# A change to a kernel

A Trainium2 kernel in raw Bass. Each change is traced through the code before it is run; then its result is given, and at the end why.

## The inputs

From the reference program:

~~~python
D_MODEL = 1024
BATCH = 1
SEQ = 256
DEPTH = 1
N_META = 16
BLOCK = 128
WINDOW = 128
ATTN_PAD = BLOCK - N_META
ATTN_WIDTH = D_MODEL // 2
HEAD_DIM = 64
N_Q_HEADS = ATTN_WIDTH // HEAD_DIM
N_KV_HEADS = 2
GQA = N_Q_HEADS // N_KV_HEADS
KV_WIDTH = N_KV_HEADS * HEAD_DIM
SSM_WIDTH = D_MODEL - ATTN_WIDTH
SSM_CH = 16
SSM_GROUPS = SSM_WIDTH // SSM_CH
SSM_STATE = 64
DT_MIN = 0.001
DT_MAX = 0.1
IN_WIDTH = ATTN_WIDTH + 2 * KV_WIDTH + SSM_WIDTH
PEER_HEADS = 8
PEER_N_KEYS = 128
PEER_EXPERTS = PEER_N_KEYS * PEER_N_KEYS
PEER_TOPK = 16
PEER_DK = 256
PEER_HALF = PEER_DK // 2
PEER_CHUNK = 256
NORM_EPS = 1e-6
MASK_VALUE = -1e30
DEPTH_2 = 2
A_HEADS = D_MODEL // (2 * HEAD_DIM)
B_HEADS = D_MODEL // (4 * HEAD_DIM)
C_HEADS = D_MODEL // (2 * HEAD_DIM)
D_HEADS = D_MODEL // (2 * HEAD_DIM)
D_KV_HEADS = D_HEADS // 4
A_W = A_HEADS * HEAD_DIM
B_W = B_HEADS * 2 * HEAD_DIM
C_W = C_HEADS * HEAD_DIM
D_W = D_HEADS * HEAD_DIM
D_KV_W = D_KV_HEADS * HEAD_DIM
MOBA_TOPK = 3
def setup_inputs(seed=0):
    out = dict(first_inputs(seed))
    for name, value in second_inputs(seed + 1).items():
        if name != "x":
            out[name + "_2"] = value
    return out
def setup_inputs(seed=0):
    import zlib
    import numpy as np
    out = dict(_drawn_inputs(seed))
    spreads = {}
    factors = {'q_norm_g': 3.518,
     'k_norm_g': 3.047,
     'attn_sinks': 38.056,
     'ssm_a_re': 8.0,
     'ssm_glu_b': 5.324,
     'attn_out_g': 3.241,
     'ssm_out_g': 3.164,
     'norm2_g': 3.062,
     'qkn_e_2': 6.618,
     'lam_e_2': 3.998,
     'subln_e_2': 4.211,
     'ln_o_2': 3.708,
     'qkn_o_2': 8.0,
     'phi_pe_2': 7.138}
    for name, (base, spread) in spreads.items():
        noise = np.random.default_rng([zlib.crc32(name.encode()), seed]).standard_normal(out[name].shape)
        drawn = base * np.exp(spread * noise) if base else spread * noise
        out[name] = jnp.asarray(drawn.astype(out[name].dtype))
    for name, factor in factors.items():
        out[name] = (out[name] * factor).astype(out[name].dtype)
    return out
~~~

## The kernel

This version passes the check below. Parts that the changes do not touch are left out, as marked.

~~~python
from contextlib import ExitStack
import numpy as np
import concourse.bass as bass
from concourse import mybir
ALU = mybir.AluOpType
ACT = mybir.ActivationFunctionType
AX = mybir.AxisListType
F32 = mybir.dt.float32
U32 = mybir.dt.uint32
P = 128
D = 1024
KT = D // P
SEQ = 256
QT = SEQ // P
META = 16
TOK = META + SEQ
DH = 64
# ... lines 18 to 27 left out
SPAN = META + P
PH = 8
NKEY = 128
TOPK = 16
# ... lines 32 to 60 left out
class Weights:
# ... lines 62 to 64 left out
        self.dram = dram
        self.next = 0
        self.done_with = {}
    def free(self, i, sem, value):
        self.done_with[i] = (sem, value)
# ... lines 70 to 79 left out
    def wait(self, pe, i):
        pe.wait_ge(self.loaded[i % RING], 16 * (i // RING + 1))
    def at(self, i, k, a, b):
        return self.ring[:, i % RING, k, a:b]
class Signal:
    def __init__(self, sem):
        self.sem, self.total = sem, 0
# ... lines 87 to 89 left out
    def add(self, n=1):
        self.of.total += n
        return self.of.sem, n
    def at(self, n):
        return self.of.sem, self.base + n
class Chain:
    def __init__(self, eng, sem):
        self.eng, self.sem, self.n = eng, sem, 0
    def step(self, ins):
        self.mark(ins)
        self.wait()
    def mark(self, ins):
        self.n += 1
        ins.then_inc(*self.sem.add())
    def wait(self, behind=0):
        if self.n > behind:
            self.eng.wait_ge(*self.sem.at(self.n - behind))
def bc(ap, n):
    return ap.unsqueeze(2).to_broadcast([ap.shape[0], ap.shape[1], n])
def bm(ap, n):
    return ap.unsqueeze(1).to_broadcast([ap.shape[0], n, ap.shape[1]])
class Room:
    def __init__(self, nc, at, end):
        self.nc, self.start, self.at, self.end = nc, at, at, end
    def sb(self, name, shape, dt=F32):
        size = -(-int(np.prod(shape[1:])) * 4 // 32) * 32
        assert self.at + size <= self.end, (name, self.at + size - self.end)
        a = self.nc.alloc_sbuf_tensor_at(name, shape, dt, offset=self.at)
        self.at += size
        return a
class Tensors:
    def __init__(self, nc, core):
        self.nc, self.core, self.signals = nc, core, {}
        self.pe, self.dve, self.act, self.pool, self.sp = nc.tensor, nc.vector, nc.scalar, nc.gpsimd, nc.sync
    def sem(self, name):
        if name not in self.signals:
            self.signals[name] = Signal(self.core.enter_context(self.nc.semaphore(name)))
        return Span(self.signals[name])
    def col(self, name):
        return self.cols[:, slice(*COLS[name])]
    def row(self, name):
        return self.rows[:, slice(*ROWS[name])]
class Stage:
    def __init__(self, t, name):
        self.t, self.name = t, name
    def sb(self, name, shape, dt=F32):
        return self.t.room.sb(f"{self.name}_{name}", shape, dt)
    def sem(self, name):
        return self.t.sem(name)
# ... lines 139 to 142 left out
        self.t.room.at = self.mark
def steps(*programs):
    live = list(programs)
    while live:
        live = [p for p in live if next(p, live) is not live]
        yield
def beside(main, other, per):
    owed = 0.0
    for _ in main:
        owed += per
        while owed >= 1.0:
            next(other, None)
            owed -= 1.0
        yield
def one_by_one(*stages):
    for stage in stages:
        yield from stage()
def paced(*stages):
    for stage, rate in stages:
        lane, owed, live = stage(), 0.0, True
        while live:
            owed += rate
            while owed >= 1.0 and live:
                owed -= 1.0
                live = next(lane, lane) is not lane
            yield
def run(lane):
# ... lines 170 to 299 stand in the diff
            t.w.free(1, *summed.at(1))
# ... lines 301 to 307 stand in the diff
        if T == 1:
            t.w.free(2, *summed.at(2))
# ... lines 310 to 327 stand in the diff
def head_norm1(t, T):
    squared, rooted, normed, turned, placed = (
        t.sem(x) for x in ("h_squared", "h_rooted", "h_normed", "h_turned", "h_placed"))
    hd = lambda a: a.rearrange("p (h d) -> p h d", d=DH)
    n = 2 if T == 0 else 1
    def act():
        t.act.wait_ge(*t.qkv_ready[T])
        t.act.activation(t.hsq[:, 0:512], t.qn[:, T, :], ACT.Square)
        t.act.activation(t.hsq[:, 512:640], t.kv[:, T, 0:P], ACT.Square).then_inc(*squared.add())
        if T == 0:
            t.act.activation(t.hsqm[:, :], t.kvm[:, 0:P], ACT.Square).then_inc(*squared.add())
        yield
        t.act.wait_ge(*normed.at(1))
        t.act.activation(t.hrt[:, 0:10], t.hss[:, 0:10], ACT.Sqrt, bias=t.col("eps"),
                         scale=1.0 / DH).then_inc(*rooted.add())
        if T == 0:
            t.act.wait_ge(*normed.at(2))
            t.act.activation(t.hrt[0:META, 10:12], t.hss[0:META, 10:12], ACT.Sqrt, bias=t.col("eps")[0:META],
                             scale=1.0 / DH).then_inc(*rooted.add())
        yield
    def dve():
        yield
        t.dve.wait_ge(*squared.at(1))
        t.dve.tensor_reduce(t.hss[:, 0:10], hd(t.hsq[:, :]), AX.X, ALU.add).then_inc(*normed.add())
        if T == 0:
            t.dve.wait_ge(*squared.at(2))
            t.dve.tensor_reduce(t.hss[0:META, 10:12], hd(t.hsqm[:, :]), AX.X, ALU.add).then_inc(*normed.add())
        yield
        t.dve.wait_ge(*rooted.at(n))
# ... lines 357 to 359 left out
        t.dch.wait()
        t.dve.tensor_tensor(hd(t.qx[:, :]), hd(t.qn[:, T, :]), bc(t.hrs[:, 0:8], DH), ALU.mult).then_inc(*normed.add())
        for x in range(2):
            ins = t.dve.tensor_tensor(t.kx[:, :, x, :], hd(t.kv[:, T, 0:P]), bc(t.hrs[:, 8:10], DH), ALU.mult)
        ins.then_inc(*normed.add())
        if T == 0:
            for x in range(2):
                ins = t.dve.tensor_tensor(t.kxm[:, :, x, :], hd(t.kvm[:, 0:P]), bc(t.hrs[0:META, 10:12], DH), ALU.mult)
            ins.then_inc(*normed.add())
# ... lines 369 to 371 left out
        t.dve.tensor_scalar(t.QTt[:, T, :, :], t.PS[2][:, :].rearrange("p (a m) -> p a m", a=4), t.col("qn"), -0.125,
                            ALU.mult, ALU.mult).then_inc(*placed.add())
# ... lines 374 to 376 left out
        if T == 0:
            t.dve.tensor_scalar(t.KTt[:, :, SEQ:],
                                t.PS[3][:, 2 * P:2 * P + 2 * META].rearrange("p (g m) -> p g m", g=2),
                                t.col("kn"), None, ALU.mult).then_inc(*placed.add())
        t.heads_ready[T] = placed.at(3 if T == 0 else 2)
        yield
    def pe():
# ... lines 384 to 390 stand in the diff
        for a in range(4):
            ins = t.pe.transpose(t.PS[2][:, a * P:(a + 1) * P], t.qx[:, a * P:(a + 1) * P], t.ident[:, :])
        ins.then_inc(*turned.add())
        t.pe.wait_ge(*normed.at(n + 2))
        for g in range(2):
            ins = t.pe.transpose(t.PS[3][:, g * P:(g + 1) * P], t.kx[:, g].rearrange("p x d -> p (x d)"), t.ident[:, :])
        if T == 0:
            t.pe.wait_ge(*normed.at(n + 3))
            for g in range(2):
                ins = t.pe.transpose(t.PS[3][:, 2 * P + g * META:2 * P + (g + 1) * META],
                                     t.kxm[:, g].rearrange("p x d -> p (x d)"), t.ident[0:META, 0:META])
        ins.then_inc(*turned.add())
        yield
    return steps(act(), dve(), pe())
def attention1(t, T):
    scored, least, expd, sunk, turned, placed, mixed, written = (
        t.sem(x) for x in ("a_scored", "a_least", "a_expd", "a_sunk", "a_turned", "a_placed", "a_mixed", "a_written"))
# ... lines 408 to 410 left out
    bias = t.window[:, P:] if T == 0 else t.window[:, :]
# ... lines 412 to 414 left out
    def pe():
        t.pe.wait_ge(*t.heads_ready[T])
        t.pe.wait_ge(*t.qkv_ready[1])
# ... lines 418 to 437 left out
        def mix(h):
# ... lines 439 to 446 left out
            ins.then_inc(*mixed.add())
# ... lines 448 to 480 left out
    def act():
        for i in range(NU + 5):
            if 4 <= i <= NU + 3:
                h = i - 4
                t.act.wait_ge(*turned.at(h + 1))
                if h >= 2:
                    t.act.wait_ge(*mixed.at(h - 1))
                n = T + 1
                t.act.activation(t.apt[:, h % 2, 0:n, :], t.PS[2][:, 0:n * P].rearrange("p (n m) -> p n m", m=P),
                                 ACT.Copy)
                t.act.activation(t.apt[0:META, h % 2, n, :], t.PS[2][0:META, n * P:(n + 1) * P],
                                 ACT.Copy).then_inc(*placed.add())
            if 1 <= i <= NU:
                h = i - 1
                t.act.wait_ge(*least.at(h + 1))
                if h >= R:
                    t.act.wait_ge(*turned.at(h - R + 1))
                t.act.activation(t.ap[:, h % R, 0:width], t.as_[:, h % R, 0:width], ACT.Exp, bias=t.amn[:, h:h + 1],
                                 scale=-1.0, accum_out=t.aden[:, h:h + 1]).then_inc(*expd.add())
            if i == NU + 2:
                t.act.wait_ge(*sunk.at(1))
                t.act.activation(t.adsk[:, :], t.adsk[:, :], ACT.Exp).then_inc(*sunk.add())
            yield
    return steps(pe(), dve(), act())
def mix_attention(t, T):
    rooted, turned, placed, summed, added = (
        t.sem(x) for x in ("m_rooted", "m_turned", "m_placed", "m_summed", "m_added"))
    f = load_of("w_out", T)
    banks = (t.PS[3], t.PS[2])
    def pe():
        t.pe.wait_ge(*t.attn_ready[T])
        t.pe.wait_ge(*t.heads_ready[1])
        for a in range(4):
            ins = t.pe.transpose(t.PS[2][:, a * P:(a + 1) * P], t.attn[T][:, a * P:(a + 1) * P], t.ident[:, :])
        ins.then_inc(*turned.add())
        yield
        yield
        for c in range(2):
            t.pe.wait_ge(*placed.at(1))
            t.w.wait(t.pe, f + c)
            for k in range(4):
                ins = t.pe.matmul(banks[c][:, :], t.mT[:, k, :], t.w.at(f + c, k, 0, 512), start=k == 0, stop=k == 3)
            ins.then_inc(*summed.add())
            yield
    def act():
        t.act.wait_ge(*t.attn_ready[T])
        t.ach.step(t.act.activation(t.zs[:, :, :].rearrange("p a m -> p (a m)"), t.attn[T][:, :], ACT.Square,
                                    accum_out=t.ssq[:, 3:4]))
        t.act.activation(t.root[:, 3:4], t.ssq[:, 3:4], ACT.Sqrt, bias=t.col("eps"),
                         scale=1.0 / 512).then_inc(*rooted.add())
        yield
    def dve():
        yield
        t.dve.wait_ge(*turned.at(1))
        t.dve.tensor_tensor(t.mT[:, :, :], t.PS[2][:, :].rearrange("p (a m) -> p a m", a=4),
                            bc(t.col("mix")[:, 0:4], P), ALU.mult).then_inc(*placed.add())
        t.dve.wait_ge(*rooted.at(1))
        t.dch.step(t.dve.reciprocal(t.rstd[:, 3:4], t.root[:, 3:4]))
        yield
        yield
        for c in range(2):
            t.dve.wait_ge(*summed.at(c + 1))
            t.dve.scalar_tensor_tensor(t.X[:, T, c * 512:(c + 1) * 512], banks[c][:, :], t.rstd[:, 3:4],
                                       t.X[:, T, c * 512:(c + 1) * 512], ALU.mult, ALU.add).then_inc(*added.add())
            yield
        t.half_added[T] = added.at(2)
    return steps(pe(), act(), dve())
def tables(t):
# ... lines 549 to 551 left out
    dts, turns, sines, folded = (t.sem(x) for x in ("t_dts", "t_turns", "t_sines", "t_folded"))
    W = SPAN + 1
    def act():
        t.act.activation(dt_, t.col("logdt"), ACT.Exp).then_inc(*dts.add())
        t.act.wait_ge(*turns.at(1))
        t.act.activation(mag, u1, ACT.Exp).then_inc(*dts.add())
        yield
        t.act.wait_ge(*turns.at(2))
        t.act.activation(SIN[:, :, :], SIN[:, :, :], ACT.Sin, scale=6.283185).then_inc(*sines.add())
        t.act.activation(COS[:, :, :], COS[:, :, :], ACT.Sin, bias=t.col("halfpi"),
                         scale=-6.283185).then_inc(*sines.add())
        t.sines = sines.at(2)
        yield
    def dve():
# ... lines 566 to 606 left out
        for a in range(4):
            ins = t.dve.tensor_scalar(t.diagd[:, a, :], t.ident[:, :], t.col("ssm_d")[:, a:a + 1], None, ALU.mult)
        ins.then_inc(*folded.add())
        t.folded = folded.at(1)
        yield
    return steps(act(), dve())
def ssm(t, T):
# ... lines 614 to 621 stand in the diff
    COS, SIN, rT = t.COS, t.SIN, t.r2
# ... lines 623 to 629 stand in the diff
        def drive(j):
            r = 32 * (j % 4)
            if j >= 2:
                t.pe.wait_ge(*rotated.at(j - 1))
            for x, b in ((0, t.br), (1, t.bi)):
                ins = t.pe.matmul(drive_b[j % 2][:, x * W:(x + 1) * W], b[r:r + 32, j // 4, :],
                                  t.uT[r:r + 32, j // 4, c0:c0 + W], start=True, stop=True)
            ins.then_inc(*driven.add())
        def out(j):
            a, r = divmod(j, 4)
            if j == 0:
                t.pe.wait_ge(*t.folded)
# ... lines 642 to 654 stand in the diff
            yield
# ... lines 656 to 670 stand in the diff
        if T == 1:
            t.dve.wait_ge(*t.state_ready)
            t.dve.wait_ge(*t.scores_ready[0])
        def rotate(j):
            t.dve.wait_ge(*driven.at(j + 1))
            p = drive_b[j % 2][:, 0:2 * W].rearrange("p (x m) -> p x m", x=2)
            t.dch.mark(t.dve.tensor_tensor(a4, p, bm(COS[:, j, 0:W], 2), ALU.mult))
            t.dve.tensor_tensor(b4, p, bm(SIN[:, j, 0:W], 2), ALU.mult).then_inc(*rotated.add())
# ... lines 679 to 686 left out
        def add(j):
            t.dch.wait()
            t.dve.wait_ge(*rotated.at(j + 1))
            t.dve.wait_ge(*scanned.at(j))
            t.dch.mark(t.dve.tensor_tensor(v2[:, 0, :], a4[:, 0, :], b4[:, 1, :], ALU.add))
            t.dch.mark(t.dve.tensor_tensor(v2[:, 1, :], a4[:, 1, :], b4[:, 0, :], ALU.subtract))
        def turn_back(j):
# ... lines 694 to 699 left out
            ins.then_inc(*back.add())
        for j in range(ST + 1):
# ... lines 702 to 711 left out
            t.dch.wait()
            yield
        for _ in range(4):
# ... lines 715 to 720 left out
        t.dve.tensor_tensor(t.zs[:, :, :], t.zT[:, :, :], t.sg[:, :, :], ALU.mult).then_inc(*closed.add())
        t.mixed_ready[T] = closed.at(2)
        yield
    def pool():
        if T == 1:
            return
        for j in range(ST + 1):
            yield
            if j >= 1:
                t.pool.wait_ge(*scanned.at(j))
                t.pool.tensor_copy(t.last[:, :, j - 1], rT[:, (j - 1) % 2, :, W - 1]).then_inc(*kept.add())
# ... lines 732 to 738 left out
        t.pch.wait()
# ... lines 740 to 743 left out
    def act():
        for j in range(ST + 2):
            yield
            yield
            if j >= 5 and (j - 5) % 4 == 0:
                a = (j - 5) // 4
# ... lines 750 to 758 stand in the diff
    return steps(pe(), dve(), pool(), act())
def close_mixer(t, T):
    squared, summed, rooted, added, turned, placed, normed = (
        t.sem(x) for x in ("c_squared", "c_summed", "c_rooted", "c_added", "c_turned", "c_placed", "c_normed"))
    f = load_of("w_out", T)
    one = t.col("one")
    def pe():
        t.pe.wait_ge(*t.mixed_ready[T])
        for c in range(2):
            t.w.wait(t.pe, f + c)
            for k in range(4):
                ins = t.pe.matmul(t.PS[4 + c][:, :], t.mT[:, k, :], t.w.at(f + c, 4 + k, 0, 512), start=k == 0,
                                  stop=k == 3)
# ... lines 772 to 782 stand in the diff
                ins = t.pe.transpose(t.PS[6 + h][:, k * P:(k + 1) * P],
                                     t.X[:, T, (4 * h + k) * P:(4 * h + k + 1) * P], t.ident[:, :])
            ins.then_inc(*turned.add())
            yield
    def act():
# ... lines 788 to 797 stand in the diff
        t.act.activation(t.root[:, 5:6], t.ssq[:, 5:6], ACT.Sqrt, bias=t.col("eps"),
# ... lines 799 to 805 stand in the diff
        t.dch.step(t.dve.reciprocal(t.rstd[:, 4:5], t.root[:, 4:5]))
        for c in range(2):
            t.dve.wait_ge(*summed.at(c + 1))
# ... lines 809 to 819 stand in the diff
        t.dve.reciprocal(t.rstd[:, 5 + T:6 + T], t.root[:, 5:6]).then_inc(*normed.add())
        t.dve.wait_ge(*normed.at(1))
        t.dve.scalar_tensor_tensor(t.HN[:, T, :], t.X[:, T, :], t.rstd[:, 5 + T:6 + T], t.row("norm2"), ALU.mult,
                                   ALU.mult).then_inc(*normed.add())
        t.rstd_ready[T], t.tokens_normed[T] = normed.at(1), normed.at(2)
        yield
    return steps(pe(), act(), dve())
def query(t, T):
    queried, qcopied, turned, placed, scored, kept = (
        t.sem(x) for x in ("q_queried", "q_copied", "q_turned", "q_placed", "q_scored", "q_kept"))
    f = load_of("w_query", T)
    NC = PH // 2
    def pe():
        t.pe.wait_ge(*t.x_turned[T])
        def project(i):
            t.w.wait(t.pe, f + i)
# ... lines 836 to 869 left out
    def act():
# ... lines 871 to 874 left out
        for i in range(NC):
# ... lines 876 to 878 left out
            t.act.activation(t.qs[:, :], t.PS[4 + i % 2][:, :], ACT.Copy,
                             scale=t.rstd[:, 5 + T:6 + T]).then_inc(*qcopied.add())
# ... lines 881 to 885 left out
            t.act.activation(t.qT[:, :, :], t.PS[6][:, :].rearrange("p (x m) -> p x m", x=4),
                             ACT.Copy).then_inc(*placed.add())
# ... lines 888 to 891 left out
            t.act.activation(t.S[:, 4 * i:4 * i + 4, :], t.PS[7][:, :].rearrange("p (x m) -> p x m", x=4),
                             ACT.Copy).then_inc(*kept.add())
# ... lines 894 to 897 left out
class Peer:
    NI, RD, G = QT * PH, 3, 2
    def __init__(self, t, room, rows, slots):
        NI = self.NI
        self.t, self.rows, self.slots = t, rows, slots
# ... lines 903 to 911 left out
        self.expd, self.dotted, self.geld, self.acted, self.diagd, self.spent, self.total = (
            t.sem(x) for x in ("expd", "dotted", "geld", "acted", "diagd", "spent", "total"))
# ... lines 914 to 926 left out
        T, h = divmod(it, PH)
# ... lines 928 to 965 left out
    def scale(self, m):
# ... lines 967 to 999 left out
    def weigh(self, it):
        act = self.t.act
        act.wait_ge(*self.chosen.at(it + 1))
        act.activation(self.ex[:, it, :], self.sc[:, it % 2, :], ACT.Exp, bias=self.nm[:, it:it + 1],
                       accum_out=self.den[:, it:it + 1]).then_inc(*self.expd.add())
    def scalar(self):
        t = self.t
        N = self.NI * TOPK
        for n in range(N + 1):
# ... lines 1009 to 1011 left out
            if n and n % self.G == 0:
                m = n // self.G - 1
                t.act.wait_ge(*self.acted.at(m + 1))
                for d in range(self.G * m, self.G * m + self.G):
                    if d >= self.RD:
                        t.act.wait_ge(*self.spent.at(d - self.RD + 1))
                    t.act.activation(self.diag[:, d % self.RD, :], t.ident[:, :], ACT.Copy,
                                     scale=self.A[:, d // TOPK, d % TOPK:d % TOPK + 1]).then_inc(*self.diagd.add())
# ... lines 1020 to 1056 left out
def norm_transpose(nc, core, name, t, src, gain, groups, weights, meta=None, first=None):
    G = max(groups, 1)
# ... lines 1059 to 1062 left out
    NP = len(parts)
    with Stage(t, name) as s:
# ... lines 1065 to 1067 left out
        rstd = s.sb("rstd", [P, NP * G])
        xn = s.sb("xn", [P, NP, D]) if groups else None
        summed, mean, root, normed, turned, placed, vchain, achain = (
            s.sem(x) for x in ("summed", "mean", "root", "normed", "turned", "placed", "vchain", "achain"))
        with nc.Block(no_gpsimd_drain=True) as block:
# ... lines 1073 to 1076 left out
            def _(act):
                if groups:
                    ch = Chain(act, achain)
                    for a, rows, _, i in parts:
                        if first is not None:
                            act.wait_ge(first[i], 16)
                        for g in range(G):
                            ch.step(act.activation(sq[0:rows, 0:w], a[:, g * w:(g + 1) * w], ACT.Square,
                                                   accum_out=ss[0:rows, i * G + g:i * G + g + 1]))
# ... lines 1086 to 1090 left out
            def _(dve):
                ch = Chain(dve, vchain)
                def place(n):
                    a, rows, c0, i = parts[n]
# ... lines 1095 to 1138 left out
        for a, _ in groups:
            self.offs.append(self.offs[-1] + a.shape[1])
        self.sq = s.sb("h_sq", [P, 2, 8, DH])
        self.ss, self.rt, self.rstd = (s.sb(x, [P, self.offs[-1]]) for x in ("h_ss", "h_rt", "h_rstd"))
        self.squared, self.mean, self.root = s.sem("h_squared"), s.sem("h_mean"), s.sem("h_root")
        self.steps = s.sem("h_steps")
# ... lines 1145 to 1173 left out
def project(nc, core, name, t, jobs, weights, loads=(), ahead=None, norms=(), spans=None):
    with Stage(t, name) as s:
        summed, out_v, out_a, landed = (s.sem(x) for x in ("summed", "out_v", "out_a", "landed"))
# ... lines 1177 to 1239 left out
def head_norm(nc, core, name, t, parts, weights, ready=()):
    with Stage(t, name) as s:
# ... lines 1242 to 1246 left out
        rstd = s.sb("rstd", [P, total])
        xn = s.sb("xn", [P, total, DH])
        squared, mean, root, normed, turned, placed, vchain = (
            s.sem(x) for x in ("squared", "mean", "root", "normed", "turned", "placed", "vchain"))
# ... lines 1251 to 1256 left out
        with nc.Block(no_gpsimd_drain=True) as block:
# ... lines 1258 to 1275 left out
            def _(dve):
# ... lines 1277 to 1287 left out
                def scale(n):
# ... lines 1289 to 1330 left out
def attention(nc, core, name, t, units, outs, weights, bias, sinks=None, twice=None):
    NU = len(units)
    R = 3
    with Stage(t, name) as s:
# ... lines 1335 to 1343 left out
        scored, least, expd, sunk, counted, turned, placed, mixed, written, vch = (
# ... lines 1345 to 1353 left out
        with nc.Block(no_gpsimd_drain=True) as block:
# ... lines 1355 to 1458 left out
            def _(act):
                for i in range(NU):
# ... lines 1461 to 1465 left out
                    act.activation(pr[:, i % R, 0:w], sb_[:, i % R, 0:w], ACT.Exp, bias=mn[:, i:i + 1],
                                   scale=-1.0, **kw).then_inc(*expd.add())
                    if sinks is not None:
                        act.activation(dsk[:, i:i + 1], sinks(i), ACT.Exp, bias=mn[:, i:i + 1],
                                       scale=-1.0).then_inc(*sunk.add())
def even_gates(nc, core, t, pj, o3, weights):
    with Stage(t, "egate") as s:
# ... lines 1473 to 1477 left out
        sgz, lams, lexp, vch, squared, mean, root = (
# ... lines 1479 to 1549 left out
def compress(nc, core, t, pj, ck, weights):
    NC = 15
    with Stage(t, "cmp") as s:
# ... lines 1553 to 1559 left out
        loaded, doubled, turned, placed, hidden, pcopied, active, done, vch = (
            s.sem(x) for x in ("loaded", "doubled", "turned", "placed", "hidden", "pcopied", "active", "done",
                               "vch"))
        with nc.Block(no_gpsimd_drain=True) as block:
            @block.sync
            def _(sp):
                sp.dma_start(w1[:, :, :, :], t.dram["phi_w1"]).then_inc(*loaded.add(16))
                sp.dma_start(w2[:, :, :], t.dram["phi_w2"]).then_inc(*loaded.add(16))
                sp.dma_start(pe_t[:, :, :], t.dram["phi_pe"]).then_inc(*loaded.add(16))
# ... lines 1569 to 1591 left out
            def _(pe):
                pe.wait_ge(*doubled.at(1))
                for i in range(QT * 4):
# ... lines 1595 to 1597 left out
                    pe.transpose(t.PS[i % 4][:, 0:P], dbl[:, q, a].rearrange("p x d -> p (x d)"),
                                 t.ident[:, :]).then_inc(*turned.add())
# ... lines 1600 to 1619 left out
            def _(act):
                act.wait_ge(*hidden.at(2))
                act.wait_ge(*pcopied.at(1))
                for x in range(2):
                    act.activation(hid[:, x, :], t.PS[5][:, x * 2 * NC:(x + 1) * 2 * NC], ACT.Silu,
                                   bias=pcol[:, x:x + 1]).then_inc(*active.add())
def first_block(t, dram):
    t.constants, t.late, t.ssm_in, t.keys_in = (
        t.core.enter_context(t.nc.semaphore(x)) for x in ("constants_in", "late_in", "ssm_in", "keys_in"))
# ... lines 1629 to 1635 stand in the diff
    t.COS, t.SIN = (area.sb(x, [P, ST, SPAN + 1]) for x in ("cos", "sin"))
    t.br, t.bi = (area.sb(x, [P, 4, P]) for x in ("br", "bi"))
    t.cpr, t.cnr, t.cni = (area.sb(x, [P, ST, 2 * SC]) for x in ("cpr", "cnr", "cni"))
    t.diagd = area.sb("diagd", [P, 4, P])
    start = area.at
    t.a4, t.b4 = (area.sb(x, [P, 2, SPAN]) for x in ("a4", "b4"))
    t.v2, t.r2 = area.sb("v2", [P, 2, SPAN]), area.sb("r2", [P, 2, 2, SPAN])
    over = Room(t.nc, start, area.at)
# ... lines 1644 to 1646 left out
    t.xt = Room(t.nc, start, area.at).sb("xt", [P, KT, P])
    t.uT = area.sb("uT", [P, 4, TOK])
    t.zT, t.sg, t.mT, t.zs = (area.sb(x, [P, 4, P]) for x in ("zT", "sg", "mT", "zs"))
    t.small = area.sb("small", [P, 12, ST])
    t.last, t.state, t.st4 = area.sb("last", [P, 2, ST]), area.sb("state", [P, 2, ST]), area.sb("st4", [P, 4, ST])
    t.ssq, t.root, t.rstd = (area.sb(x, [P, 8]) for x in ("ssq", "root", "rstd"))
    t.S = area.sb("S", [P, 2 * PH, NKEY])
    t.HN = area.sb("HN", [P, QT, D])
    start = area.at
    t.keys = area.sb("keys", [P, 2 * PH, NKEY])
    over = Room(t.nc, start, area.at)
    t.cr, t.ci, t.ct = (over.sb(x, [P, ST, 2 * SC]) for x in ("cr", "ci", "ct"))
    attn1 = area.sb("attn1", [P, 512])
    slots = (area.end - area.at - 12000) // (2 * D * 4)
    start = area.at
    rows = area.sb("expert_rows", [P, slots, 2 * D])
    over = Room(t.nc, start, area.at)
# ... lines 1664 to 1674 stand in the diff
    t.QTt, t.KTt = over.sb("QTt", [P, QT, 4, P]), over.sb("KTt", [P, 2, SEQ + META])
    t.as_, t.ap = (over.sb(x, [P, 3, SEQ + META]) for x in ("as", "ap"))
    t.apt = over.sb("apt", [P, 2, 3, P])
    t.nsink, t.amn, t.adsk, t.aden, t.arden = (over.sb(x, [P, PH]) for x in ("nsink", "amn", "adsk", "aden", "arden"))
    t.attn = [over.sb("attn0", [P, 512]), attn1]
    print("over", over.end-over.at)
    for a, n in ((t.ident[:, :], "ident"), (t.cols[:, :], "cols")):
        t.act.dma_start(a, dram[n]).then_inc(t.constants, 16)
    for a, n in ((t.rows[:, :], "rows"), (t.window[:, :], "window")):
        t.act.dma_start(a, dram[n]).then_inc(t.late, 16)
    for a, n in ((t.br, "b_re"), (t.bi, "b_im"), (t.cr, "c_re"), (t.ci, "c_im")):
# ... lines 1686 to 1701 stand in the diff
    t.w.pump(t.sp)
    run(close_mixer(t, 0))
    t.w.pump(t.sp)
    run(query(t, 0))
    run(peer.begin())
    t.w.pump(t.sp)
# ... lines 1708 to 1711 left out
    for n, _ in enumerate(steps(peer.vector(), peer.scalar(), peer.tensor())):
        next(rest, None)
        if n == 140:
            assert 1 in t.scores_ready
            t.sp.wait_ge(*t.mixed_ready[1])
            for a, m in ((t.bias[:, :, :], "alibi"), (t.count[:, :], "count"), (t.cbias[:, :, :, :], "cbias")):
                t.sp.dma_start(a, dram[m]).then_inc(bias_in, 16)
        t.w.pump(t.sp)
    for engine in (t.pe, t.dve, t.act, t.pool, t.sp):
        engine.wait_ge(*peer.total.at(2 * QT))
    t.dve.wait_ge(bias_in, 48)
def second_block(nc, core, t, dram, out, w):
# ... lines 1724 to 1729 left out
    def causal(Qt, Kt, Vs, vcol, width, of_out, cols_of, kv=None, vw=DH):
# ... lines 1731 to 1813 left out
    with nc.Block(no_gpsimd_drain=True) as block:
        @block.sync
        def _(sp):
            sp.dma_start(out.rearrange("(q p) d -> p q d", p=P), t.X[:, :, :]).then_inc(saved, 16)
            sp.wait_ge(saved, 16)
def build(nc, dram, out):
    with ExitStack() as core:
        t = Tensors(nc, core)
        t.dram = dram
        t.PS = [core.enter_context(nc.psum_tensor(f"bank{i}", [P, 512], F32)) for i in range(8)]
        fixed = Room(nc, SBUF_FROM, SBUF_TO)
        t.ident, t.cols, t.rows = fixed.sb("ident", [P, P]), fixed.sb("cols", [P, NCOLS]), fixed.sb("rows", [P, NROWS])
        t.X = fixed.sb("x_res", [P, QT, D])
        t.w = Weights(nc, core, fixed.sb("w_ring", [P, RING, KT, CHUNK]), dram)
# ... lines 1828 to 1835 stand in the diff
    p = np.arange(P)[:, None]
    c = np.arange(2 * P)[None, :]
    dist = p + P - c
    slopes = 2.0 ** -np.arange(1, 9)
    alibi = np.where(dist[:, None, :] >= 0, slopes[None, :, None] * dist[:, None, :], MASKED)
# ... lines 1841 to 1850 left out
    rows = np.zeros(NROWS, f)
    def col(name, a):
        cols[:, slice(*COLS[name])] = a
    tiles = lambda a: np.asarray(a).reshape(-1, P).T
    col("norm1", tiles(i["norm1_g"][0]))
# ... lines 1856 to 1897 left out
def kernel(**inputs):
# ... lines 1899 to 1902 left out
    dram = {k: nc.dram_tensor(f"in_{k}", a.shape, mybir.dt.from_np(a.dtype), kind="ExternalInput").ap()
# ... lines 1904 to 1908 left out
~~~

## The check

Each version is built for the chip and then run in the instruction-level simulator with its race detector on. The run must end, and the outputs must be finite and agree with the reference within bounds. A version can fail by a data race, a semaphore race, a deadlock, NaN or inf, wrong values, a read of memory that it has not written, or a refusal by the build. The simulator fills memory that was never written with NaN and refuses most reads of bytes that still belong to an earlier tile.

## Change 1, to the kernel above

~~~diff
--- before.py
+++ after.py
@@ -170,130 +170,80 @@
     for _ in lane:
         pass
 def norm1(t, T):
-    turned, placed, rooted = (t.sem(x) for x in ("n_turned", "n_placed", "n_rooted"))
-    x, xt, c0 = t.X[:, T, :], t.xt1[T], META if T == 0 else 0
-    def pe():
-        t.pe.wait_ge(t.constants, 32)
-        t.pe.wait_ge(t.tokens[T], 16)
-        if T == 1:
-            t.pe.wait_ge(*t.qkv_ready[0])
-        for h in range(2):
-            for k in range(4):
-                ins = t.pe.transpose(t.PS[h][:, k * P:(k + 1) * P], x[:, (4 * h + k) * P:(4 * h + k + 1) * P],
-                                     t.ident[:, :])
-            ins.then_inc(*turned.add())
-        if T == 0:
-            t.pe.wait_ge(t.tokens[2], 16)
-            for k in range(KT):
-                ins = t.pe.transpose(t.PS[2][:, k * META:(k + 1) * META], t.xm[:, k * P:(k + 1) * P],
-                                     t.ident[0:META, 0:META])
-            ins.then_inc(*turned.add())
-        yield
+    turned, placed, rooted, normed = (t.sem(x) for x in ("n_turned", "n_placed", "n_rooted", "n_normed"))
+    rows, c0 = (META, 0) if T == 2 else (P, META + T * P)
+    x = t.xm[:, :] if T == 2 else t.X[:, T, :]
+    xn = t.xmn[:, :] if T == 2 else t.HN[:, T, :]
+    banks = ((t.PS[0], t.PS[1]), (t.PS[3], t.PS[4]), (t.PS[2],))[T]
+    per = KT // len(banks)
     def act():
         t.act.wait_ge(t.constants, 32)
         t.act.wait_ge(t.tokens[T], 16)
-        t.ach.step(t.act.activation(t.junk[:, :], x, ACT.Square, accum_out=t.ssq[:, T:T + 1]))
-        t.act.activation(t.root[:, T:T + 1], t.ssq[:, T:T + 1], ACT.Sqrt, bias=t.col("eps"),
+        t.ach.step(t.act.activation(xn, x, ACT.Square, accum_out=t.ssq[0:rows, T:T + 1]))
+        t.act.activation(t.root[0:rows, T:T + 1], t.ssq[0:rows, T:T + 1], ACT.Sqrt, bias=t.col("eps")[0:rows],
                          scale=1.0 / D).then_inc(*rooted.add())
-        if T == 0:
-            t.act.wait_ge(t.tokens[2], 16)
-            t.ach.step(t.act.activation(t.junk[0:META, :], t.xm[:, :], ACT.Square, accum_out=t.ssq[0:META, 2:3]))
-            t.act.activation(t.root[0:META, 2:3], t.ssq[0:META, 2:3], ACT.Sqrt, bias=t.col("eps")[0:META],
-                             scale=1.0 / D).then_inc(*rooted.add())
+        yield
+        t.act.wait_ge(*normed.at(1))
+        t.act.activation(xn, x, ACT.Copy, scale=t.rstd[0:rows, T:T + 1]).then_inc(*normed.add())
+        yield
+    def pe():
+        yield
+        t.pe.wait_ge(*normed.at(2))
+        for h, bank in enumerate(banks):
+            for k in range(per):
+                ins = t.pe.transpose(bank[:, k * rows:(k + 1) * rows], xn[:, (per * h + k) * P:(per * h + k + 1) * P],
+                                     t.ident[0:rows, 0:rows])
+            ins.then_inc(*turned.add())
         yield
     def dve():
-        yield
-        for h in range(2):
+        t.dve.wait_ge(*rooted.at(1))
+        t.dve.reciprocal(t.rstd[0:rows, T:T + 1], t.root[0:rows, T:T + 1]).then_inc(*normed.add())
+        yield
+        yield
+        for h, bank in enumerate(banks):
             t.dve.wait_ge(*turned.at(h + 1))
-            t.dve.tensor_tensor(xt[:, 4 * h:4 * h + 4, c0:c0 + P],
-                                t.PS[h][:, :].rearrange("p (k m) -> p k m", k=4),
-                                bc(t.col("norm1")[:, 4 * h:4 * h + 4], P), ALU.mult).then_inc(*placed.add())
-        t.dve.wait_ge(*rooted.at(1))
-        t.dve.reciprocal(t.rstd[:, T:T + 1], t.root[:, T:T + 1]).then_inc(*placed.add())
-        t.placed1[T] = placed.at(3)
-        if T == 0:
-            t.dve.wait_ge(*turned.at(3))
-            t.dve.tensor_tensor(xt[:, :, 0:META], t.PS[2][:, 0:KT * META].rearrange("p (k m) -> p k m", k=KT),
-                                bc(t.col("norm1"), META), ALU.mult).then_inc(*placed.add())
-            t.dve.wait_ge(*rooted.at(2))
-            t.dve.reciprocal(t.rstd[0:META, 2:3], t.root[0:META, 2:3]).then_inc(*placed.add())
-            t.placed1[2] = placed.at(5)
-        yield
-    return steps(pe(), act(), dve())
-def project_u(t, T):
-    summed, copied, turned, placed = (t.sem(x) for x in ("u_summed", "u_copied", "u_turned", "u_placed"))
-    main, back = (t.PS[3], t.PS[5]) if T == 0 else (t.PS[2], t.PS[3])
-    xt, c0 = t.xt1[T], META if T == 0 else 0
-    d0 = META + T * P
+            t.dve.tensor_tensor(t.XT[:, per * h:per * h + per, c0:c0 + rows],
+                                bank[:, 0:per * rows].rearrange("p (k m) -> p k m", k=per),
+                                bc(t.col("norm1")[:, per * h:per * h + per], rows), ALU.mult).then_inc(*placed.add())
+        t.placed1[T] = placed.at(len(banks))
+        yield
+    return steps(act(), dve(), pe())
+def project_u(t):
+    summed, copied = t.sem("u_summed"), t.sem("u_copied")
+    banks = (t.PS[5], t.PS[6], t.PS[7], t.PS[2])
     def pe():
+        for T in range(3):
+            t.pe.wait_ge(*t.placed1[T])
         t.w.wait(t.pe, 0)
-        t.pe.wait_ge(*t.placed1[T])
-        if T == 1:
-            t.pe.wait_ge(*t.u_ready[0])
-        for k in range(KT):
-            ins = t.pe.matmul(main[:, :], xt[:, k, c0:c0 + P], t.w.at(0, k, 0, 512), start=k == 0, stop=k == KT - 1)
-            if k == KT // 2 - 1:
-                yield
-        ins.then_inc(*summed.add())
-        if T == 1:
-            t.w.free(0, *summed.at(1))
-        if T == 0:
-            t.pe.wait_ge(*t.placed1[2])
+        for a in range(4):
             for k in range(KT):
-                ins = t.pe.matmul(t.PS[4][0:META, :], xt[:, k, 0:META], t.w.at(0, k, 0, 512), start=k == 0,
+                ins = t.pe.matmul(banks[a][:, 0:TOK], t.w.at(0, k, a * P, (a + 1) * P), t.XT[:, k, :], start=k == 0,
                                   stop=k == KT - 1)
             ins.then_inc(*summed.add())
-        yield
-        yield
-        t.pe.wait_ge(*copied.at(1))
+            yield
+        t.w.free(0, *summed.at(4))
+    def act():
         for a in range(4):
-            ins = t.pe.transpose(back[:, a * P:(a + 1) * P], t.un[:, a * P:(a + 1) * P], t.ident[:, :])
-        ins.then_inc(*turned.add())
-        if T == 0:
-            t.pe.wait_ge(*copied.at(2))
-            for a in range(4):
-                ins = t.pe.transpose(t.PS[2][:, a * META:(a + 1) * META], t.um[:, a * P:(a + 1) * P],
-                                     t.ident[0:META, 0:META])
-            ins.then_inc(*turned.add())
-        yield
-    def act():
-        yield
-        yield
-        t.act.wait_ge(*summed.at(1))
-        t.act.wait_ge(*t.placed1[T])
-        t.act.activation(t.un[:, :], main[:, :], ACT.Copy, scale=t.rstd[:, T:T + 1]).then_inc(*copied.add())
-        if T == 0:
-            t.act.wait_ge(*summed.at(2))
-            t.act.wait_ge(*t.placed1[2])
-            t.act.activation(t.um[:, :], t.PS[4][0:META, :], ACT.Copy,
-                             scale=t.rstd[0:META, 2:3]).then_inc(*copied.add())
-        yield
-    def dve():
-        for _ in range(4):
-            yield
-        t.dve.wait_ge(*turned.at(1))
-        t.dve.tensor_copy(t.uT[:, :, d0:d0 + P],
-                          back[:, :].rearrange("p (a m) -> p a m", a=4)).then_inc(*placed.add())
-        if T == 0:
-            t.dve.wait_ge(*turned.at(2))
-            t.dve.tensor_copy(t.uT[:, :, 0:META],
-                              t.PS[2][:, 0:4 * META].rearrange("p (a m) -> p a m", a=4)).then_inc(*placed.add())
-        t.u_ready[T] = placed.at(2 if T == 0 else 1)
-        yield
-    return steps(pe(), act(), dve())
+            t.act.wait_ge(*summed.at(a + 1))
+            t.act.activation(t.uT[:, a, :], banks[a][:, 0:TOK], ACT.Copy).then_inc(*copied.add())
+            yield
+        t.u_ready = copied.at(4)
+    return steps(pe(), act())
 def project_qkv(t, T):
     summed, copied = t.sem("qkv_summed"), t.sem("qkv_copied")
-    xt, c0 = t.xt1[T], META if T == 0 else 0
+    c0 = META + T * P
     qb = t.PS[3] if T == 0 else t.PS[1]
     def pe():
         t.w.wait(t.pe, 1)
+        if T == 1:
+            t.pe.wait_ge(*t.qkv_ready[0])
         for k in range(KT):
-            ins = t.pe.matmul(t.PS[0][:, 0:256], xt[:, k, c0:c0 + P], t.w.at(1, k, 0, 256), start=k == 0,
+            ins = t.pe.matmul(t.PS[0][:, 0:256], t.XT[:, k, c0:c0 + P], t.w.at(1, k, 0, 256), start=k == 0,
                               stop=k == KT - 1)
         ins.then_inc(*summed.add())
         if T == 0:
             for k in range(KT):
-                ins = t.pe.matmul(t.PS[1][0:META, 0:256], xt[:, k, 0:META], t.w.at(1, k, 0, 256), start=k == 0,
+                ins = t.pe.matmul(t.PS[1][0:META, 0:256], t.XT[:, k, 0:META], t.w.at(1, k, 0, 256), start=k == 0,
                                   stop=k == KT - 1)
             ins.then_inc(*summed.add())
         else:
@@ -301,7 +251,7 @@
         yield
         t.w.wait(t.pe, 2)
         for k in range(KT):
-            ins = t.pe.matmul(qb[:, :], xt[:, k, c0:c0 + P], t.w.at(2, k, 0, 512), start=k == 0, stop=k == KT - 1)
+            ins = t.pe.matmul(qb[:, :], t.XT[:, k, c0:c0 + P], t.w.at(2, k, 0, 512), start=k == 0, stop=k == KT - 1)
             if k == KT // 2 - 1:
                 yield
         ins.then_inc(*summed.add())
@@ -310,18 +260,15 @@
         yield
     def act():
         t.act.wait_ge(*summed.at(1))
-        t.act.wait_ge(*t.placed1[T])
-        t.act.activation(t.kv[:, T, :], t.PS[0][:, 0:256], ACT.Copy, scale=t.rstd[:, T:T + 1]).then_inc(*copied.add())
+        t.act.activation(t.kv[:, T, :], t.PS[0][:, 0:256], ACT.Copy).then_inc(*copied.add())
         if T == 0:
             t.act.wait_ge(*summed.at(2))
-            t.act.wait_ge(*t.placed1[2])
-            t.act.activation(t.kvm[:, :], t.PS[1][0:META, 0:256], ACT.Copy,
-                             scale=t.rstd[0:META, 2:3]).then_inc(*copied.add())
+            t.act.activation(t.kvm[:, :], t.PS[1][0:META, 0:256], ACT.Copy).then_inc(*copied.add())
         yield
         yield
         n = 3 if T == 0 else 2
         t.act.wait_ge(*summed.at(n))
-        t.act.activation(t.qn[:, T, :], qb[:, :], ACT.Copy, scale=t.rstd[:, T:T + 1]).then_inc(*copied.add())
+        t.act.activation(t.qn[:, T, :], qb[:, :], ACT.Copy).then_inc(*copied.add())
         t.qkv_ready[T] = copied.at(n)
         yield
     return steps(pe(), act())
@@ -384,7 +331,7 @@
         yield
         yield
         yield
-        t.pe.wait_ge(*t.u_ready[1])
+        t.pe.wait_ge(*t.u_ready)
         t.pe.wait_ge(*normed.at(n + 1))
         if T == 1:
             t.pe.wait_ge(*t.attn_ready[0])
@@ -614,8 +561,9 @@
     W = SPAN if T == 0 else P
     c0 = 0 if T == 0 else SPAN
     off = W - P
-    drive_b, gate = (t.PS[4], t.PS[5]), t.PS[4]
+    drive_b = (t.PS[4], t.PS[5])
     y = [t.PS[6 + a % 2][:, (a // 2) * P:(a // 2 + 1) * P] for a in range(4)]
+    gate = [t.PS[6 + o // 2][:, (2 + o % 2) * P:(3 + o % 2) * P] for o in range(4)]
     driven, rotated, scanned, back, read, kept, geld, gated, sigd, closed = (
         t.sem(x) for x in ("s_driven", "s_rotated", "s_scanned", "s_back", "s_read", "s_kept", "s_geld",
                            "s_gated", "s_sigd", "s_closed"))
@@ -623,7 +571,7 @@
     a4, b4, v2 = t.a4[:, :, 0:W], t.b4[:, :, 0:W], t.v2[:, :, 0:W]
     g = load_of("glu_w", T)
     def pe():
-        t.pe.wait_ge(*t.u_ready[T])
+        t.pe.wait_ge(*t.u_ready)
         t.pe.wait_ge(t.ssm_in, 64)
         if T == 1:
             t.pe.wait_ge(*t.scores_ready[0])
@@ -642,13 +590,21 @@
             if r == 0:
                 if a >= 2:
                     t.pe.wait_ge(*geld.at(a - 1))
-                t.pe.matmul(y[a], t.diagd[:, a, :], t.uT[:, a, c0 + off:c0 + W], start=True, stop=False,
+                t.pe.matmul(y[a], t.diagd[:, a, :], t.uT[:, a, c0 + off:c0 + W], start=a < 2, stop=False,
                             skip_group_check=True)
             t.pe.wait_ge(*back.at(j + 1))
             for n, (x, c) in enumerate(((0, t.cpr), (1, t.cni), (2, t.cni), (3, t.cnr))):
                 ins = t.pe.matmul(y[a][32 * r:32 * r + 32, :], c[:, j, :], t.g4[:, j % 2, x, :],
                                   start=False, stop=n == 3, skip_group_check=True)
             ins.then_inc(*read.add())
+        def gates(a):
+            t.pe.wait_ge(*geld.at(a + 1))
+            if a == 0:
+                t.w.wait(t.pe, g)
+            for o in range(4):
+                ins = t.pe.matmul(gate[o], t.w.at(g, a, o * P, (o + 1) * P), t.zT[:, a, :], start=False, stop=a == 3,
+                                  skip_group_check=True)
+            ins.then_inc(*gated.add())
         for j in range(ST + 2):
             if j < ST:
                 drive(j)
@@ -656,15 +612,12 @@
             if j >= 2:
                 out(j - 2)
             yield
-            yield
-        t.w.wait(t.pe, g)
-        for a in range(4):
-            t.pe.wait_ge(*geld.at(a + 1))
-            for o in range(4):
-                ins = t.pe.matmul(gate[:, o * P:(o + 1) * P], t.w.at(g, a, o * P, (o + 1) * P), t.zT[:, a, :],
-                                  start=a == 0 and o == 0, stop=a == 3, skip_group_check=True)
-        ins.then_inc(*gated.add())
-        t.w.free(g, *gated.at(1))
+            if j >= 8 and j % 4 == 0:
+                gates(j // 4 - 2)
+            yield
+        gates(2)
+        gates(3)
+        t.w.free(g, *gated.at(4))
         yield
     def dve():
         t.dve.wait_ge(*t.sines)
@@ -750,9 +703,9 @@
                 t.act.wait_ge(*read.at(4 * a + 4))
                 t.act.activation(t.zT[:, a, :], y[a], ACT.Gelu).then_inc(*geld.add())
             yield
-        t.act.wait_ge(*gated.at(1))
+        t.act.wait_ge(*gated.at(4))
         for o in range(4):
-            ins = t.act.activation(t.sg[:, o, :], gate[:, o * P:(o + 1) * P], ACT.Sigmoid,
+            ins = t.act.activation(t.sg[:, o, :], gate[o], ACT.Sigmoid,
                                    bias=t.col("glu_b")[:, o:o + 1])
         ins.then_inc(*sigd.add())
         yield
@@ -772,11 +725,11 @@
             ins.then_inc(*summed.add())
             t.w.free(f + c, *summed.at(c + 1))
             yield
-        t.pe.wait_ge(*squared.at(1))
-        for k in range(4):
-            ins = t.pe.matmul(t.PS[6][:, 0:1], t.sg[:, k, :], one, start=k == 0, stop=k == 3)
-        ins.then_inc(*summed.add())
-        yield
+            if c == 0:
+                t.pe.wait_ge(*squared.at(1))
+                for k in range(4):
+                    ins = t.pe.matmul(t.PS[6][:, 0:1], t.sg[:, k, :], one, start=k == 0, stop=k == 3)
+                ins.then_inc(*squared.add())
         for h in range(2):
             t.pe.wait_ge(*added.at(h + 1))
             for k in range(4):
@@ -788,10 +741,10 @@
         t.act.wait_ge(*t.mixed_ready[T])
         t.act.activation(t.sg[:, :, :], t.zs[:, :, :], ACT.Square).then_inc(*squared.add())
         yield
-        yield
-        t.act.wait_ge(*summed.at(3))
+        t.act.wait_ge(*squared.at(2))
         t.act.activation(t.root[:, 4:5], t.PS[6][:, 0:1], ACT.Sqrt, bias=t.col("eps"),
                          scale=1.0 / 512).then_inc(*rooted.add())
+        yield
         yield
         t.act.wait_ge(*added.at(2))
         t.ach.step(t.act.activation(t.HN[:, T, :], t.X[:, T, :], ACT.Square, accum_out=t.ssq[:, 5:6]))
@@ -799,7 +752,6 @@
                          scale=1.0 / D).then_inc(*rooted.add())
         yield
     def dve():
-        yield
         yield
         t.dve.wait_ge(*t.half_added[T])
         t.dve.wait_ge(*rooted.at(1))
@@ -809,11 +761,12 @@
             t.dve.scalar_tensor_tensor(t.X[:, T, c * 512:(c + 1) * 512], t.PS[4 + c][:, :], t.rstd[:, 4:5],
                                        t.X[:, T, c * 512:(c + 1) * 512], ALU.mult, ALU.add).then_inc(*added.add())
         yield
+        yield
         for h in range(2):
             t.dve.wait_ge(*turned.at(h + 1))
             t.dve.tensor_tensor(t.xt[:, 4 * h:4 * h + 4, :], t.PS[6 + h][:, :].rearrange("p (k m) -> p k m", k=4),
                                 bc(t.col("norm2")[:, 4 * h:4 * h + 4], P), ALU.mult).then_inc(*placed.add())
-            yield
+        yield
         t.x_turned[T] = placed.at(2)
         t.dve.wait_ge(*rooted.at(2))
         t.dve.wait_ge(*added.at(2))
@@ -1629,7 +1582,7 @@
     t.tokens = [t.core.enter_context(t.nc.semaphore(f"tokens_in{i}")) for i in range(3)]
     t.dch, t.ach, t.pch = (Chain(e, t.sem(x)) for e, x in ((t.dve, "dve_chain"), (t.act, "act_chain"),
                                                            (t.pool, "pool_chain")))
-    t.placed1, t.u_ready, t.qkv_ready, t.heads_ready, t.attn_ready, t.half_added = ({} for _ in range(6))
+    t.placed1, t.qkv_ready, t.heads_ready, t.attn_ready, t.half_added = ({} for _ in range(5))
     t.mixed_ready, t.x_turned, t.rstd_ready, t.tokens_normed, t.scores_ready = ({} for _ in range(5))
     t.head_scored = [t.sem(f"head_scored{T}") for T in range(QT)]
     area = t.area
@@ -1664,11 +1617,10 @@
     peer = Peer(t, area, rows, slots)
     print("slots", slots, area.end - area.at, over.end-over.at)
     t.window = over.sb("window", [P, 2 * P + META])
-    start = over.at
-    t.xm, t.junk = over.sb("xm", [META, D]), t.HN[:, 1, :]
-    t.xt1 = [over.sb("xt0", [P, KT, META + P]), over.sb("xt1", [P, KT, P])]
-    t.un, t.um = over.sb("un", [P, 512]), Room(t.nc, start, over.at).sb("um", [META, 512])
+    t.xm = over.sb("xm", [META, D])
+    t.xmn = Room(t.nc, over.at, over.end).sb("xmn", [META, D])
     t.qn, t.kv, t.kvm = over.sb("qn", [P, QT, 512]), over.sb("kv", [P, QT, 256]), over.sb("kvm", [META, 256])
+    t.XT = over.sb("x_t1", [P, KT, TOK])
     t.qx, t.kx, t.kxm = over.sb("qx", [P, 512]), over.sb("kx", [P, 2, 2, DH]), over.sb("kxm", [META, 2, 2, DH])
     t.hsq, t.hsqm = over.sb("hsq", [P, 640]), over.sb("hsqm", [META, P])
     t.hss, t.hrt, t.hrs = (over.sb(x, [P, 12]) for x in ("hss", "hrt", "hrs"))
@@ -1686,16 +1638,20 @@
         t.act.dma_start(a[:, :, :], dram[n]).then_inc(t.ssm_in, 16)
     t.sp.dma_start(t.X[:, 0, :], dram["x"][0:P, :]).then_inc(t.tokens[0], 16)
     t.sp.dma_start(t.xm[:, :], dram["meta_tokens"]).then_inc(t.tokens[2], 16)
+    t.sp.dma_start(t.X[:, 1, :], dram["x"][P:SEQ, :]).then_inc(t.tokens[1], 16)
     t.w.pump(t.sp)
-    t.sp.dma_start(t.X[:, 1, :], dram["x"][P:SEQ, :]).then_inc(t.tokens[1], 16)
+    table = tables(t)
     run(norm1(t, 0))
-    front = one_by_one(lambda: project_u(t, 0), lambda: project_qkv(t, 0))
-    run(beside(tables(t), front, 3))
+    run(norm1(t, 2))
+    next(table)
+    run(norm1(t, 1))
+    next(table)
+    front = one_by_one(lambda: project_u(t), lambda: project_qkv(t, 0))
+    run(beside(table, front, 3))
     run(front)
     t.sp.wait_ge(*t.folded)
     t.sp.dma_start(t.keys[:, :, :], dram["keys"]).then_inc(t.keys_in, 16)
-    mixer = one_by_one(lambda: norm1(t, 1), lambda: project_u(t, 1), lambda: project_qkv(t, 1),
-                       lambda: head_norm1(t, 0), lambda: attention1(t, 0), lambda: head_norm1(t, 1),
+    mixer = one_by_one(lambda: project_qkv(t, 1), lambda: head_norm1(t, 0), lambda: attention1(t, 0), lambda: head_norm1(t, 1),
                        lambda: mix_attention(t, 0), lambda: attention1(t, 1))
     run(beside(ssm(t, 0), mixer, 1.05))
     run(mixer)
@@ -1828,8 +1784,9 @@
         t.area, t.room = Room(nc, fixed.at, SBUF_TO), Room(nc, fixed.at, SBUF_TO)
         t.bias, t.count = t.room.sb("alibi", [P, 8, 2 * P]), t.room.sb("count", [P, 2 * P])
         t.cbias = t.room.sb("cbias", [P, QT, 8, 15])
-        t.XT, t.mixed = t.room.sb("x_t", [P, KT, SEQ]), t.room.sb("mixed", [P, QT, D])
+        xt2, t.mixed = t.room.sb("x_t", [P, KT, SEQ]), t.room.sb("mixed", [P, QT, D])
         first_block(t, dram)
+        t.XT = xt2
         second_block(nc, core, t, dram, out, t.w)
 def constants():
     f = np.float32
~~~

### Trace

1. The diff, hunk by hunk.
- `norm1`: one call per tile T=0,1,2; normalises into `HN[:, T]` or `xmn`, transposes into banks 0/1, 3/4 or 2, places into `t.XT`; new `normed`.
- `project_u`: one call, banks 5, 6, 7, 2, writes `uT` transposed; `u_ready` becomes a single pair.
- `project_qkv`: reads `t.XT`; `rstd` scales go; T=1 waits `qkv_ready[0]`.
- `head_norm1`: waits `*t.u_ready`.
- `ssm`: `gate` moves from bank 4 to columns 256..511 of banks 6 and 7; `y` uses `start=a < 2`; `gates(a)` joins the j loop; `gated` target becomes 4.
- `close_mixer`: the norm matmul moves between the two c trips; `squared` counts to 2; yields move.
- `first_block`, `build`: `xt0`, `xt1`, `un`, `um` go, `x_t1` and `xmn` come; issue order changes; `t.XT` is rebound to `xt2` afterwards.

2. `norm1` ordering. Can Square and Copy collide on `xn`? `t.ach.step` waits for the Square, and Copy waits `normed.at(1)`, which follows `rooted`. DVE makes the first increment and ACT the second, after waiting on the first. In the next call DVE's increment follows `turned`, which PE gives only after `normed.at(2)`, so increments of two calls cannot swap. PE's wait on `normed.at(2)` gives it finished bytes, and the transpose uses `ident[0:rows, 0:rows]`. This closes.

3. Memory. `xmn` starts where `qn` starts: 4096 bytes each. Does `qn` get written while `xmn` is live? `qn` is written after `summed`, PE having waited `placed1[2]`, which follows the transposes of `xmn`; closed. `x_t1` takes 8·272·4 = 8704 bytes, equal to old 4608 + 4096, and `un` (2048) is gone, so space shrinks. `XT` columns are meta 0..15, tile 0 16..143, tile 1 144..271: all of TOK = 272.

4. `project_u`: stationary `[128,128]`, moving `[128,272]`, output 272 columns, 1088 bytes of a 2048-byte bank. Bank 2 held the meta transposes; the `placed1[2]` wait covers DVE's read of them. Bank 5 next serves `drive`, whose PE waits `*t.u_ready` = `copied.at(4)`. Legal and ordered.

5. `project_qkv`. T=0 writes banks 0, 1 and 3, all read earlier by `norm1`'s DVE; PE waited all three `placed1` entries. T=1 rewrites banks 0 and 1 after `qkv_ready[0]`. The removed `placed1` waits on ACT guarded only `rstd` operands that are gone.

6. Tables. `next(table)` puts table work between `norm1` calls. ACT waits `turns.at(1)` in its first step; the DVE lines that raise it are left out, so whether they fall in DVE's first step is not shown.

7. `ssm`, the number of trips. `y` has four entries and `a, r = divmod(j, 4)`, while ACT takes `a = (j - 5) // 4` for j up to ST+1; four Gelus need j = 17, and `b[..., j // 4, :]` has four slices. So ST = 16 and PE's loop runs j = 0..17.

8. Bits in banks 6 and 7. The Trainium skill's PSUM page says a first matmul's start flag clears the bits of the whole bank on the quadrants written, and a matmul without it overwrites where clear and adds where set. `y[0]` starts bank 6 at `out(0)`, j = 2; `y[1]` starts bank 7 at `out(4)`, j = 6. `y[2]` and `y[3]` have `start=False`, so their columns are first overwritten. `gates(0)` at j = 8 comes after both starts, so it overwrites as well. Sound.

9. Bank sharing with Gelu during the loop. `gates(0)` waits `geld.at(1)`, so ACT has left `y[0]`; ACT cannot start `y[1]` before `read.at(8)`, from `out(7)` at j = 9. At j = 10..11 `out(8)` and `out(9)` use bank 6 while ACT may read `y[1]` in bank 7. `gates(1)` at j = 12 waits `geld.at(2)`. `out(12)` at j = 14 uses bank 7 while ACT may read `y[2]` in bank 6. No conflict in these trips.

10. The calls of `gates`. The guard is `if j >= 8 and j % 4 == 0: gates(j // 4 - 2)`. j = 8 gives `gates(0)`, j = 12 gives `gates(1)`, j = 16 gives `gates(2)`, because 16 is inside `range(18)`. After the loop stand `gates(2)` and `gates(3)`. Is block 2 accumulated twice? Yes: the second `gates(2)` has `start=False`, the bits are set, and the same product is added again. `gated` is raised five times, as a = 0, 1, 2, 2, 3.

11. Consequence for the waits. ACT waits `gated.at(4)`, reached by the second `gates(2)`. The fifth set, `gates(3)`, waits only `geld.at(4)`, which ACT raises in its own loop before the Sigmoids. Does anything hold the Sigmoids behind `gates(3)`? ACT's next lines are `t.act.wait_ge(*gated.at(4))` and reads of `gate[o]`; no later wait on PE appears. So ACT reads banks 6 and 7 while PE may be writing the same columns. The PSUM page calls simultaneous access to one bank and quadrant by two engines a collision. Nor does PE's in-order issue help, since the count of 4 only covers the set before.

12. The ring slot has the same miscount: `t.w.free(g, *gated.at(4))` lets a refill of that slot begin while `gates(3)` still reads `t.w.at(g, 3, ...)`. Whether a refill follows at once depends on unprinted `pump`. The next `ssm` call takes a new `Span`; the surplus count is included in `total`, so the miscount need not carry over if its base is taken from there.

13. `close_mixer`. PE waits `squared.at(1)` from ACT, raises 2, and ACT waits 2. The later transposes into bank 6 wait `added`, which DVE raises after `rooted.at(1)`, hence after ACT read bank 6. This is closed.

14. Weighing. The unordered Sigmoid read against `gates(3)` is certain from the printed lines, in the first `ssm` call already. Doubled block 2 would also give wrong gate values, but only at the output comparison, after a race detector would have spoken. The unseen table lines leave a small chance of a deadlock. The forecast is a data race on the gate columns of banks 6 and 7, ranked first, then wrong values.

Verdict before the run: it fails with a data race (chance of passing: 3 in 100).

### Result

The version failed with a data race.

~~~text
PsumBankConflict: PSUM bank conflict (core 0): Activation READ(bank7) and the earlier PE WRITE(bank7) both use PSUM bank 7, partitions 0-31, and nothing orders them: the earlier instruction is PE instruction #358 and engine Activation is only synchronized with PE instructions through #354.
Prior Instruction I-1295 :  PE Matmult out=[dt.float32@bank7_set+384:[[512, 128], [1, 128]]] in=[dt.float32@zT_76_set+256:[[512, 128], [1, 128]], dt.float32@w_ring_53_set+1408:[[12288, 128], [1, 128]]] start_tensor_calc=False stop_tensor_calc=False tile_size=(128, 128) tile_position=(0, 0)  update:S[s_gated]++1
Current Instruction I-1290 : ACT Activation wait:S[s_read]>=16 out=[dt.float32@zT_76_set+384:[[512, 128], [1, 128]]] in=[dt.float32@bank7_set+128:[[512, 128], [1, 128]], 0, 1, 0] func=ActivationFunctionType.Gelu  update:S[s_geld]++1
~~~

## Trying a fix

Step 10 found the faulty line: the second `gates(2)`. Bank7+384 is `gate[3]`, zT+256 is block 2; PE #358 ends that set, after #354, the last matmul of `out(15)`, which releases ACT's fourth Gelu. A repair must issue each block once; only `gates(3)` then follows the loop.

~~~diff
--- before.py
+++ after.py
@@ -616,5 +616,4 @@
                 gates(j // 4 - 2)
             yield
-        gates(2)
         gates(3)
         t.w.free(g, *gated.at(4))
~~~

The remaining set after the loop waits `geld.at(4)`, so PE writes bank 7 only after the fourth Gelu has read it. With four sets, `gated.at(4)` covers `gates(3)` for both the Sigmoids and the ring slot, and block 2 is added once. No space or step count grows. The risk is a later fault that the stop hid, in the second `ssm` call or `close_mixer`; their printed waits appear closed, so a pass is likely. Chance of passing: 89 in 100.

The patched version passed the check.

The run confirms that with the extra call gone the build and the race detector accept the kernel and the values agree; it was not run on a chip. The patch cures the fault: block 2 is added once, and the fourth `gated` increment comes from `gates(3)`. It gives up nothing that the change set out to do, since the in-loop calls for blocks 0 to 2 stay.

## Why change 1 failed

A PE write and an ACT read of one PSUM bank and quadrant need an order between them even when their columns differ. The surplus `gates(2)` waits only `geld.at(3)`, so it is ordered after the Gelu of `y[2]` but not after that of `y[3]`. Before the change the gates wrote bank 4, apart from `y` in banks 6 and 7, so those writes and the Gelus never shared a bank.

A chip could meet this fault. The Trainium skill's PSUM page has a TensorE write and a ScalarE access to one bank and quadrant at the same time collide even on disjoint columns, mostly with wrong read data. Block 2 would also be added twice, whatever the timing (not run on a chip).

The trace in hindsight. The forecast was right, but by a wrong pair: the extra call was found, its own race was not. Step 10 decided it, with `gated` raised for a = 0, 1, 2, 2, 3.

Step 14 names the wrong pair: it forecasts "a data race on the gate columns of banks 6 and 7" from "The unordered Sigmoid read against `gates(3)`", which is a real race but not the one reported. Step 9 stopped at j = 14 and never set the post-loop call against the Gelu of `y[3]`.

The Sigmoid race, doubled block and early slot release follow from the code but were not the reported fault; the patched version has none of them.

Step 6 rested on left-out table lines; step 12 left the refill open on unprinted `pump`. The patched version, having passed, settles the table doubt for the simulator.

To carry over. When accumulation calls move into a loop with some left after it, list every index called across both, then check what each call's own wait covers against other engines' accesses to the same PSUM bank and quadrant, other columns included.
